# A change to a kernel

A Trainium2 kernel in raw Bass. Each change is traced through the code before it is run; then its result is given, and at the end why.

## The inputs

From the reference program:

~~~python
D_MODEL = 1024
BATCH = 1
SEQ = 256
DEPTH = 1
DEC_BATCH = 8
DEC_SEQ = 1
PAST_LEN = 2048
PAGE_SIZE = 128
N_META = 16
D_POOL = D_MODEL // 2
N_POOL_GROUPS = 4
POOL_GROUP = D_POOL // N_POOL_GROUPS
POOL_WINDOWS = (2, 4, 8, 16)
POOL_BUF = max(POOL_WINDOWS) - 1
D_CONV = D_MODEL // 2
CONV_WIDTH = 3
CONV_BUF = CONV_WIDTH - 1
D_IN_PROJ = D_POOL + 3 * D_CONV + 2 * D_MODEL
N_EXPERTS = 32
TOP_K = 4
D_FF = D_MODEL
SWIGLU_LIMIT = 7.0
SWIGLU_ALPHA = 1.702
MOE_BLOCK = 128
RMS_EPS = 1e-5
kernel_name = 'hybrid_pool_shortconv_moe_step'
_drawn_inputs = setup_inputs
def setup_inputs(seed: int = 0) -> dict:
    key = jax.random.key(seed)
    ks = jax.random.split(key, 24)
    n = jax.random.normal
    f32 = jnp.float32
    return {
        'x_prompt': n(ks[0], (BATCH, SEQ, D_MODEL), f32),
        'x_sample': n(ks[1], (DEC_BATCH, DEC_SEQ, D_MODEL), f32),
        'state_pool': n(ks[2], (DEPTH, DEC_BATCH, POOL_BUF, D_POOL), f32),
        'state_conv': n(ks[3], (DEPTH, DEC_BATCH, CONV_BUF, D_CONV), f32),
        'meta_tokens': n(ks[4], (N_META, D_MODEL), f32),
        'g_mix': 1.0 + 0.01 * n(ks[5], (DEPTH, D_MODEL), f32),
        'w_in': n(ks[6], (DEPTH, D_MODEL, D_IN_PROJ), f32) * D_MODEL ** -0.5,
        'w_pool_grp': n(ks[7], (DEPTH, N_POOL_GROUPS, POOL_GROUP, POOL_GROUP), f32) * POOL_GROUP ** -0.5,
        'pool_scale': 1.0 + 0.02 * n(ks[8], (DEPTH, D_POOL), f32),
        'w_pool_up': n(ks[9], (DEPTH, D_POOL, D_MODEL), f32) * D_POOL ** -0.5,
        'w_conv': n(ks[10], (DEPTH, CONV_WIDTH, D_CONV), f32) * CONV_WIDTH ** -0.5,
        'w_conv_out': n(ks[11], (DEPTH, D_CONV, D_MODEL), f32) * D_CONV ** -0.5,
        'w_o': n(ks[12], (DEPTH, D_MODEL, D_MODEL), f32) * D_MODEL ** -0.5,
        'g_ffn': 1.0 + 0.01 * n(ks[13], (DEPTH, D_MODEL), f32),
        'w_router': n(ks[14], (DEPTH, D_MODEL, N_EXPERTS), f32) * D_MODEL ** -0.5,
        'b_router': 0.01 * n(ks[15], (DEPTH, N_EXPERTS), f32),
        'w_gu': n(ks[16], (DEPTH, N_EXPERTS, D_MODEL, 2 * D_FF), f32) * D_MODEL ** -0.5,
        'b_gu': 0.01 * n(ks[17], (DEPTH, N_EXPERTS, 2 * D_FF), f32),
        'w_down': n(ks[18], (DEPTH, N_EXPERTS, D_FF, D_MODEL), f32) * D_FF ** -0.5,
        'b_down': 0.01 * n(ks[19], (DEPTH, N_EXPERTS, D_MODEL), f32),
        'g_final': 1.0 + 0.01 * n(ks[20], (D_MODEL,), f32),
    }
def setup_inputs(seed=0):
    import zlib
    import numpy as np
    out = dict(_drawn_inputs(seed))
    spreads = {}
    factors = {'b_gu': 8.0, 'b_down': 8.0, 'g_final': 5.868}
    for name, (base, spread) in spreads.items():
        noise = np.random.default_rng([zlib.crc32(name.encode()), seed]).standard_normal(out[name].shape)
        drawn = base * np.exp(spread * noise) if base else spread * noise
        out[name] = __import__('jax').numpy.asarray(drawn.astype(out[name].dtype))
    for name, factor in factors.items():
        out[name] = (out[name] * factor).astype(out[name].dtype)
    return out
~~~

## The kernel

This version passes the check below. Parts that the changes do not touch are left out, as marked.

~~~python
from contextlib import ExitStack
import concourse.bass as bass
from concourse import mybir
ALU = mybir.AluOpType
ACT = mybir.ActivationFunctionType
AXX = mybir.AxisListType.X
F32 = mybir.dt.float32
F32R = mybir.dt.float32r
BF16 = mybir.dt.bfloat16
I32 = mybir.dt.int32
U32 = mybir.dt.uint32
P = 128
D = 1024
KT = D // P
HALF = 512
CH = HALF // P
META, PROMPT, SAMPLE = 16, 256, 8
TOK = PROMPT + SAMPLE
COLS = META + TOK
NT = 3
WINDOWS = (2, 4, 8, 16)
PBUF, CBUF, CW = 15, 2, 3
E, TOPK = 32, 4
SLOTS = 64
ROUNDS = -(-TOK // SLOTS)
ITEMS = ROUNDS * E
LIMIT, ALPHA, EPS = 7.0, 1.702, 1e-5
PARTS_AT = (0, 32, 64)
ORDER = (2, 0, 1)
BD_AT = (32, 64, 96)
AHEAD = 4
HALVED = 5
WIN_SLOTS = 6
LAST_BANKS = (6, 0, 2)
# ... lines 35 to 41 stand in the diff
RANK_BANKS = (6, 4, 0)
COUNT_BANK = 7
TURN_BANKS = ((5, 6), (7, 0))
def build(nc, x_prompt, x_sample, state_pool, state_conv, meta_tokens, g_mix, w_in, w_pool_grp, pool_scale,
          w_pool_up, w_conv, w_conv_out, w_o, g_ffn, w_router, b_router, w_gu, b_gu, w_down, b_down, g_final,
          y_prompt, y_sample, new_pool_prompt, new_conv_prompt, new_pool_sample, new_conv_sample):
    with ExitStack() as ctx:
        def sb(name, shape, dt=F32):
            return ctx.enter_context(nc.sbuf_tensor(name, shape, dt))
        def sem(name):
            return ctx.enter_context(nc.semaphore(name))
        with nc.sbuf_tensor("win_low", [P, WIN_SLOTS, 2 * D], F32R) as win_low, \
                nc.sbuf_tensor("win_high", [P, 2, 2 * D], F32R) as win_high, \
                nc.sbuf_tensor("h_high", [P, KT, COLS], F32R) as h_high, \
                nc.sbuf_tensor("values", [P, 10880 - KT * COLS], F32), \
                nc.sbuf_tensor("cb_high", [P, CH, TOK], F32R) as cb_high, \
                nc.sbuf_tensor("pa_low", [P, CH, TOK], F32R) as pa_low, \
                nc.sbuf_tensor("cb_low", [P, CH, TOK], F32R) as cb_low, \
                nc.sbuf_tensor("between", [P, 14336 - 10880 - 3 * CH * TOK], F32), \
                nc.sbuf_tensor("pa_high", [P, CH, TOK], F32R) as pa_high, \
                nc.sbuf_tensor("end_of_ring", [P, 8 * 2 * D - 14336 - CH * TOK], F32), \
                nc.sbuf_tensor("h_low", [P, KT, COLS], F32R) as h_low, \
                nc.sbuf_tensor("rest_of_half", [P, CH * D - KT * COLS], F32), \
                nc.sbuf_tensor("pool_low", [P, CH, D], F32R) as pool_low:
            pass
        with nc.sbuf_tensor("first_slots", [P, 4, 2 * D], F32), \
                nc.sbuf_tensor("wo_high_1", [P, KT, HALF], F32R) as wo_high_1, \
                nc.sbuf_tensor("wo_low_1", [P, KT, HALF], F32R) as wo_low_1, \
                nc.sbuf_tensor("second_slots", [P, 7, 2 * D], F32), \
                nc.sbuf_tensor("m_low", [P, KT, PROMPT], F32R) as m_low, \
                nc.sbuf_tensor("wo_low_0", [P, KT, HALF], F32R) as wo_low_0, \
                nc.sbuf_tensor("wo_high_0", [P, KT, HALF], F32R) as wo_high_0:
            pass
        gu_ring = sb("gu_ring", [P, 2 * KT, 2 * D])
        down_ring = sb("down_ring", [P, KT, D])
        Y = sb("Y", [P, NT, D])
        with nc.sbuf_tensor("m_high", [P, 7, HALF], F32R) as m_high:
            pass
        XP = sb("XP", [P, 7, D], BF16)
        work = sb("work", [P, 2112])
        table = sb("table", [P, ITEMS + 2, 2 * NT])
        bias_gu = sb("bias_gu", [P, E, 2, CH, 2])
        ident = sb("ident", [P, P])
        slot_no = sb("slot_no", [P, 2 * SLOTS])
        pick = sb("pick", [P, NT, SLOTS], BF16)
        pick_first = sb("pick_first", [P, SLOTS])
        first_scale = sb("first_scale", [P, 1])
        pick_twice = sb("pick_twice", [P, NT, 2 * SLOTS])
        XgT = sb("XgT", [P, KT, SLOTS])
# ... lines 91 to 93 left out
        spread = sb("spread", [P, NT, P], F32R)
        spread_last = sb("spread_last", [P, NT, P], F32R)
        slot_gate = sb("slot_gate", [P, 1])
        slot_gate_last = sb("slot_gate_last", [P, 1])
        actT = sb("actT", [P, CH, 2, SLOTS])
# ... lines 99 to 104 stand in the diff
        cur = sb("cur", [P, NT])
        cur_back = sb("cur_back", [P, 2 * NT])
        stat = sb("stat", [P, 4, NT])
        more_sb = sb("more_sb", [P, 1], I32)
        PS = ctx.enter_context(nc.psum_tensor("PS", [P, 8, HALF], F32))
        hgu = work[:, 0:1024]
        sig = work[:, 1024:1536]
# ... lines 112 to 119 stand in the diff
        down_last = gu_ring[:, 0:4, :].rearrange("p s (k n) -> p (s k) n", k=2)
        g_fin_all = gu_ring[:, 4, 0:D]
        low = gu_ring[:, KT:2 * KT, :].rearrange("p k n -> p (k n)")
        uT = low[:, 2240:3360].rearrange("p (k t) -> p k t", t=COLS)
        cT = low[:, 3360:4480].rearrange("p (k t) -> p k t", t=COLS)
        bT = low[:, 4480:5536].rearrange("p (k t) -> p k t", t=TOK)
        cvT = low[:, 5536:6656].rearrange("p (k t) -> p k t", t=COLS)
        gatesT = low[:, 6656:10880].rearrange("p (k t) -> p k t", t=TOK)
        pmT = low[:, 10880:11936].rearrange("p (k t) -> p k t", t=TOK)
        paT = low[:, 11936:12992].rearrange("p (k t) -> p k t", t=TOK)
        cbT = low[:, 12992:14048].rearrange("p (k t) -> p k t", t=TOK)
        mT = low[:, 14336:16384].rearrange("p (k t) -> p k t", t=PROMPT)
        mT_samp = sb("mT_samp", [P, KT, SAMPLE])
        below = sb("below", [P, P])
        bgu_rows = low[:, 6656:6656 + HALF]
        pool_rows = low[0:SAMPLE * PBUF, 8704:9216]
        conv_rows = low[0:SAMPLE * CBUF, 9216:9728]
        param_rows = low[0:16, 9728:9856]
        g_mix_row = work[0:1, 0:D]
        one_row = work[0:1, D:D + P]
# ... lines 140 to 142 left out
        done_mark = sb("done_mark", [P, 1])
        eps = sb("eps", [P, 1])
        samp_second = sb("samp_second", [SAMPLE, D], BF16)
        XN1 = low[:, 10880:13952].rearrange("p (t n) -> p t n", t=NT)
        samp_stage = work[0:SAMPLE, 0:D]
        wr = sb("wr", [P, KT, E])
        br_all = sb("br_all", [P, E])
        bdown_rows = [Y[at:at + E, 2, :] for at in BD_AT]
        GT = [work[at:at + E, 1536:1536 + P] for at in BD_AT]
        rests = {(2, 0): rest_high[:], (2, 1): rest_low[:],
# ... lines 153 to 156 left out
        def route(where, n):
            at = taken[where]
# ... lines 159 to 161 left out
        ones = sb("ones", [P, P], BF16)
# ... lines 163 to 211 left out
        third_part = sem("third_part")
# ... lines 213 to 218 left out
        z_done = sem("z_done")
        z_kept = sem("z_kept")
        cv_done = sem("cv_done")
# ... lines 222 to 227 stand in the diff
        pa_ready = sem("pa_ready")
        branches = sem("branches")
        up_rounded = sem("up_rounded")
# ... lines 231 to 265 left out
        stored = sem("stored")
# ... lines 267 to 297 left out
        def h_pieces(h):
            return [h[:, 4 * q:4 * q + 4, META + P * t:META + P * t + P] for t in range(2) for q in range(2)] + \
                [h[:, :, COLS - SAMPLE:COLS], h[:, :, 0:META]]
        def turned_pieces():
# ... lines 302 to 307 stand in the diff
            elif n < 16:
                pe.wait_ge(cv_done, n - 11)
            else:
                pe.wait_ge(z_kept, n - 3)
        @block.sync
        def _(sp):
            sp.dma_start(g_mix_row, g_mix).then_inc(gmix_landed, 16)
            sp.dma_start(Y[:, 0, :], x_prompt[0, 0:P, :]).then_inc(x_landed[0], 16)
            def load_rows():
                for c in range(CH):
                    sp.dma_start(bgu_rows[E * c:E * c + E, :], b_gu[0, :, HALF * c:HALF * c + HALF]
# ... lines 319 to 335 left out
            def load_wo(h):
                sp.dma_start(wo_half[h], w_o[0].rearrange("(k p) n -> p k n", p=P)[:, :, HALF * h:HALF * h + HALF]
# ... lines 338 to 457 left out
            for t in range(2):
                sp.wait_ge(fin, t + 1)
                sp.dma_start(y_prompt[0, t * P:(t + 1) * P, :], Y[:, t, :]).then_inc(stored, 16)
            sp.wait_ge(fin, 3)
            sp.dma_start(y_sample[:, 0, :], Y[0:SAMPLE, 2, :]).then_inc(stored, 16)
            sp.wait_ge(stored, 16 * 9)
        @block.gpsimd
        def _(pool):
            nc.gpsimd.memset(ident[:], 0.0).then_inc(consts, 1)
# ... lines 467 to 487 left out
        def _(act):
            act.dma_start(Y[:, 1, :], x_prompt[0, P:2 * P, :]).then_inc(x_landed[1], 16)
            act.dma_start(Y[0:SAMPLE, 2, :], x_sample[:, 0, :]).then_inc(x_landed[2], 16)
            act.dma_start(Y[SAMPLE:SAMPLE + META, 2, :], meta_tokens).then_inc(x_landed[2], 16)
# ... lines 492 to 496 left out
            for t in range(NT):
                rows = slice(0, P if t < 2 else SAMPLE + META)
# ... lines 499 to 505 left out
            def round_half(half):
                act.wait_ge(win_landed[0], 16)
                nc.scalar.activation(by_chunk(win_high[:, 0, :], half), by_chunk(gu_ring[:, 0, :], half),
                                     ACT.Copy).then_inc(win_rounded, 1)
            def round_block(b):
# ... lines 511 to 513 left out
                nc.scalar.activation(win_high[:, b % 2, :], gu_ring[:, b % WIN_SLOTS, :],
                                     ACT.Copy).then_inc(win_rounded, 1)
            def round_up(half):
                act.wait_ge(up_landed, 16)
                nc.scalar.activation(pool_high[:, 2 * half:2 * half + 2, :], pool_up[:, 2 * half:2 * half + 2, :],
                                     ACT.Copy).then_inc(up_rounded, 1)
            def round_convout(half):
                act.wait_ge(convout_landed[half], 16)
# ... lines 522 to 530 stand in the diff
            for n, (high, turned) in enumerate(zip(h_pieces(h_high), turned_pieces())):
                act.wait_ge(x_turned, min(n + 1, 5))
                nc.scalar.activation(high, turned, ACT.Copy).then_inc(h_rounded, 1)
            round_half(1)
            round_block(1)
            act.dma_start(grp, w_pool_grp[0].rearrange("g c d -> c g d")).then_inc(grp_landed, 16)
            act.dma_start(new_pool_sample[0, :, 0:PBUF - 1, :], state_pool[0, :, 1:PBUF, :]).then_inc(stored, 16)
            act.dma_start(new_conv_sample[0, :, 0:CBUF - 1, :], state_conv[0, :, 1:CBUF, :]).then_inc(stored, 16)
            for b in range(NCHUNK // 2):
# ... lines 540 to 545 left out
                if b == 12:
                    round_up(0)
                    act.wait_ge(pa_ready, 4)
                    nc.scalar.activation(pa_high[:], paT, ACT.Copy).then_inc(pa_rounded, 1)
                if b == 13:
                    round_up(1)
                    nc.scalar.activation(cb_high[:], cbT, ACT.Copy).then_inc(cb_rounded, 1)
                if b == 15:
                    round_convout(1)
                if b == 4:
                    act.dma_start(wr[:].rearrange("p (m r) e -> p m r e", r=2),
                                  w_router[0].rearrange("(m p r) e -> p m r e", p=P, r=2)).then_inc(late_landed, 16)
# ... lines 558 to 576 stand in the diff
                nc.scalar.activation(wo_high[h][:, 4 * j:4 * j + 4, :], wo_half[h][:, 4 * j:4 * j + 4, :],
                                     ACT.Copy).then_inc(wo_rounded, 1)
            def round_m(k):
                act.wait_ge(summed, k + 1)
                nc.scalar.activation(m_high_of(k), mT[:, k, :].rearrange("p (t n) -> p t n", t=2),
                                     ACT.Copy).then_inc(m_rounded, 1)
# ... lines 583 to 586 left out
            round_m(1)
            round_wo(1, 0)
            round_m(2)
            round_m(3)
# ... lines 591 to 597 stand in the diff
                                     ACT.Copy).then_inc(samp_staged, 1)
            def root(n, t, squares):
                rows = slice(0, P if t < 2 else SAMPLE)
                sum_squares(t, rows, squares)
                act.wait_ge(meaned, n)
                nc.scalar.activation(stat[:, 2, t:t + 1], stat[:, 1, t:t + 1], ACT.Sqrt).then_inc(rooted, 1)
            def half_squares(n, t, h):
# ... lines 605 to 607 left out
                nc.scalar.activation(junk[rows, 0:HALF], Y[rows, t, HALF * h:HALF * h + HALF], ACT.Square,
# ... lines 609 to 614 left out
            def part(n, t, h):
                rows = slice(0, P if t < 2 else SAMPLE)
                cols = slice(HALF * h, HALF * h + HALF)
                dst = XP[:, t, cols] if t < 2 else XP[0:SAMPLE, 6, cols]
                nc.scalar.activation(dst, Y[rows, t, cols], ACT.Copy, scale=stat[rows, 3, t:t + 1]
                                     ).then_inc(first_part, 1)
            def next_part(n, t, h):
                rows = slice(0, P if t < 2 else SAMPLE)
                cols = slice(HALF * h, HALF * h + HALF)
                dst = XP[:, 2 + t, cols] if t < 2 else XP[PARTS_AT[1]:PARTS_AT[1] + SAMPLE, 6, cols]
                nc.scalar.activation(dst, rests[(t, h)][rows, :], ACT.Copy).then_inc(second_part, 1)
            def keep_turned(n, t, h):
                act.wait_ge(x2_turned, n + 1)
                if t < 2:
                    nc.scalar.activation(x2T[:, CH * h:CH * h + CH, P * t:P * t + P],
                                         PS[:, TURN_BANKS[t][h], :].rearrange("p (k t) -> p k t", k=CH),
                                         ACT.Copy).then_inc(x2_kept, 1)
                else:
                    nc.scalar.activation(x2T[:, :, 2 * P:TOK],
                                         PS[:, 4, 0:KT * SAMPLE].rearrange("p (k t) -> p k t", k=KT),
                                         ACT.Copy).then_inc(x2_kept, 1)
# ... lines 636 to 674 left out
            def back(i, way=spread, gate=slot_gate, bank=4):
                act.wait_ge(spread_turned, i + 1)
                nc.scalar.activation(way[:].rearrange("p t s -> p (t s)"), PS[:, bank, 0:NT * P],
                                     ACT.Copy).then_inc(spread_ready, 1)
                nc.scalar.activation(gate[:], PS[:, bank, NT * P:NT * P + 1], ACT.Copy).then_inc(spread_ready, 1)
            def high(i, gate=slot_gate, bank=4):
                act.wait_ge(down_used, 4 * i + 4)
                act.wait_ge(spread_ready, 2 * i + 2)
                nc.scalar.activation(y_high[:], PS[:, bank, :], ACT.Copy, scale=gate[:]).then_inc(high_ready, 1)
            def sigmoid(i):
                act.wait_ge(g_ready, i + 1)
                nc.scalar.activation(sig, hgu[:, 0:HALF], ACT.Sigmoid, scale=ALPHA).then_inc(sig_ready, 1)
            def keep_gate(i, first, before=0):
# ... lines 688 to 691 left out
                    act.wait_ge(act_ready, before + 1)
                nc.scalar.activation(hgu[:, 0:HALF], PS[:, 0, :], ACT.Copy).then_inc(gate_kept, 1)
                if not first:
                    back(before)
# ... lines 696 to 707 stand in the diff
            with act.Fori(0, more * E + (E - 3)) as m:
                item(m + 2, m + 1)
            last, before = more * E + (E - 1), more * E + (E - 2)
# ... lines 711 to 721 left out
        def _(pe):
            mm = nc.tensor.matmul
            pe.wait_ge(gmix_landed, 16)
            pe.wait_ge(dve, 1)
            for h in range(2):
                last = mm(PS[:, h, :], one_row, g_mix_row[:, HALF * h:HALF * h + HALF], start=True, stop=True)
            last.then_inc(gmix_spread, 1)
            pe.wait_ge(consts, 8)
            def warm(n):
                for _ in range(n):
                    mm(PS[:, 2, 0:P], ident[:], ident[:], start=True, stop=True)
            warm(WARM[0])
            for t in range(NT):
                pe.wait_ge(normed, 1 + t)
                rows = P if t < 2 else SAMPLE + META
                for k in range(KT):
                    out = PS[:, 4 + 2 * t + k // 4, P * (k % 4):P * (k % 4) + P] if t < 2 else \
                        PS[:, 3, rows * k:rows * k + rows]
                    last = nc.tensor.transpose(out, XN1[0:rows, t, P * k:P * k + P], ident[0:rows, 0:rows])
# ... lines 741 to 743 left out
            def turn_small_rows():
                pe.wait_ge(rows_landed, 144)
                nc.tensor.transpose(PS[:, 4, 8:24], param_rows, ident[0:16, 0:16])
                by_r = gffn_rows.rearrange("m (p r) -> m r p", r=2)
                for q in range(2):
                    last = nc.tensor.transpose(PS[:, 4, 24:32].rearrange("p (m r) -> p r m", r=2)[:, q, :], by_r[:, q, :],
                                               ident[0:CH, 0:CH])
                last.then_inc(rows_turned, 1)
                for j in range(CH):
                    last = nc.tensor.transpose(PS[:, 5, P * j:P * j + P],
                                               bgu_rows.rearrange("e (p j) -> e j p", j=CH)[:, j, :], ident[:])
                last.then_inc(rows_turned, 1)
                n = SAMPLE * PBUF
                for c in range(CH):
                    last = nc.tensor.transpose(PS[:, 6, n * c:n * c + n], pool_rows[:, P * c:P * c + P], ident[0:n, 0:n])
                last.then_inc(rows_turned, 1)
                n = SAMPLE * CBUF
                for c in range(CH):
# ... lines 762 to 768 stand in the diff
                if n >= 4:
                    z_evacuated(pe, n - 4)
                w_high, w_low = (part.rearrange("p (k n) -> p k n", k=KT)
                                 for part in (win_high[:, b % 2, :], win_low[:, b % WIN_SLOTS, :]))
                parts = ((w_high, h_high), (w_high, h_low), (w_low, h_high))
                def product(k, part, first, final):
                    w, h = parts[part]
                    return mm(PS[:, n % 4, 0:COLS - lo], w[:, k, P * (n % 2):P * (n % 2) + P], h[:, k, lo:COLS],
# ... lines 777 to 784 left out
                else:
                    pe.wait_ge(win_ready, b + 2)
                    for k in range(KT):
# ... lines 788 to 806 stand in the diff
                        mm(PS[:, 4 + g, 0:TOK], grp[:, g, :], pmT[:, g, :], start=True, stop=True
                           ).then_inc(grp_done, 1)
            def branch(n, m, of, weights, values):
                parts = tuple(zip(weights, values))
                for k in range(CH):
                    for part, (w, x) in enumerate(parts):
                        last = mm(PS[:, 4 + n % 4, 0:TOK], of(w, k, m), x[:, k, :],
# ... lines 814 to 833 left out
            def out_highs(t, h, ks=range(KT)):
                for k in ks:
                    pe.wait_ge(wo_rounded, 2 * h + k // 4 + 1)
                    pe.wait_ge(m_rounded, k + 1)
                    mm(PS[:, 2 * t + h, :], m_high_of(k)[:, t, :], wo_high[h][:, k, :], start=(k == 0), stop=False)
                    pe.wait_ge(m_split, k + 1)
                    last = mm(PS[:, 2 * t + h, :], m_low[:, k, P * t:P * t + P], wo_high[h][:, k, :],
                              start=False, stop=False)
                return last
            def out_lows(t, h, ks=range(KT)):
                for k in ks:
                    pe.wait_ge(wo_split, 2 * h + k // 4 + 1)
                    last = mm(PS[:, 2 * t + h, :], m_high_of(k)[:, t, :], wo_low[h][:, k, :], start=False,
# ... lines 847 to 853 left out
            def turn_samples():
                for k in range(KT):
                    last = nc.tensor.transpose(PS[:, 4, SAMPLE * k:SAMPLE * k + SAMPLE], by_row(SAMPLE, 2, k),
                                               ident[0:SAMPLE, 0:SAMPLE])
                last.then_inc(x2_turned, 1)
            def turn_rows(t, h):
                for k in range(CH):
                    last = nc.tensor.transpose(PS[:, TURN_BANKS[t][h], P * k:P * k + P], by_row(P, t, CH * h + k),
                                               ident[:])
                last.then_inc(x2_turned, 1)
            def route_rows(t, ks=range(KT)):
                rows = P if t < 2 else SAMPLE
                for k in ks:
                    last = mm(PS[0:rows, LOGIT_BANKS[t], E * t:E * t + E], x2T[:, k, P * t:P * t + rows], wr[:, k, :],
                              start=(k == 0), stop=(k == KT - 1))
                if ks[-1] == KT - 1:
# ... lines 870 to 875 stand in the diff
            pe.wait_ge(z_kept, 28)
            out_highs(0, 0)
            pe.wait_ge(mixed, 8)
            for h in range(2):
                pe.wait_ge(wo_landed[h], 16)
            for k in range(KT):
                for q in range(4):
                    last = mm(PS[32 * q:32 * q + SAMPLE, 4, 0:256], mT_samp[:, k, :],
# ... lines 884 to 914 left out
            count(0, ones[:], 2, True, False)
            count(0, below_small[:], 0, False, True).then_inc(ranks, 1)
            count(1, ones[:], 2, True, False)
            count(1, ones[:], 0, False, False)
# ... lines 919 to 924 stand in the diff
            def gather_parts(k, parts, first, final):
                m, q = divmod(k, 2)
                for n, (part, t) in enumerate(parts):
                    last = mm(PS[:, 5, SLOTS * k:SLOTS * k + SLOTS],
                              XP[:, part, 2 * P * m:2 * P * m + 2 * P].rearrange("t (p r) -> t r p", r=2)[:, q, :],
                              pick[:, t, :], start=(first and n == 0), stop=(final and n == len(parts) - 1))
                return last
            pe.wait_ge(third_part, 4)
            pe.wait_ge(pick_early, 2)
            for k in range(KT):
                gather_parts(k, ((0, 0), (2, 0), (4, 0), (6, 2)), k == 0, False)
            pe.wait_ge(mask_ready, 3)
            count(1, below_small[:], 1, False, True).then_inc(ranks, 1)
            for n, t in enumerate(ORDER):
                last = count(3, ones[:], t, n == 0, n == NT - 1)
            last.then_inc(counted, 1)
            fill(FILL[1])
            pe.wait_ge(pick_ready, 1)
            for k in range(KT):
                last = mm(PS[:, 5, SLOTS * k:SLOTS * k + SLOTS], by_row(P, 1, k), pick_first[:], start=False,
                          stop=(k == KT - 1))
            last.then_inc(gathered, 1)
            fill(FILL[2])
            def turn_gates():
                pe.wait_ge(mask_ready, 4)
                for t in range(NT):
                    rows = P if t < 2 else SAMPLE
                    last = nc.tensor.transpose(PS[0:E, 4, P * t:P * t + rows], G[0:rows, t, :], ident[0:rows, 0:rows])
                last.then_inc(gt_turned, 1)
# ... lines 954 to 957 left out
            def scatter(t, way=spread, bank=6, bias=False):
                halves = [(h, slice(SLOTS * h, SLOTS * h + SLOTS)) for h in range(2)]
                if bias:
                    for h, _ in halves:
                        mm(PS[:, bank + h, :], GT[t], bdown_rows[t][:, HALF * h:HALF * h + HALF],
                           start=True, stop=False)
                for h, rows in halves:
                    mm(PS[:, bank + h, :], way[rows, t, :], y_high[rows, :], start=not bias, stop=False)
                for h, rows in halves:
                    last = mm(PS[:, bank + h, :], way[rows, t, :], y_low[rows, :], start=False, stop=True)
# ... lines 968 to 973 left out
            def gate_up(i, u, landed, two_before, bias=None):
                pe.wait_ge(xg_ready, i + 1)
                for k in range(KT):
# ... lines 977 to 980 left out
                    for b in range(2):
                        for h in range(2):
                            last = mm(PS[SLOTS * h:SLOTS * h + SLOTS, b, :], XgT[:, k, :],
# ... lines 984 to 1035 left out
            pe.wait_ge(third_part, 6)
# ... lines 1037 to 1065 left out
        def _(v):
            tt, ts, stt = nc.vector.tensor_tensor, nc.vector.tensor_scalar, nc.vector.scalar_tensor_tensor
# ... lines 1068 to 1093 left out
            def rstd(n, tiles):
                ts(stat[:, 1, tiles], stat[:, 0, tiles], 1.0 / D, EPS, ALU.mult, ALU.add).then_inc(meaned, 1)
# ... lines 1096 to 1098 left out
            for t in range(NT):
# ... lines 1100 to 1104 left out
                stt(XN1[rows, t, :], Y[rows, t, :], stat[rows, 3, t:t + 1], g_mix_all[rows, :], ALU.mult,
                    ALU.mult).then_inc(normed, 1)
# ... lines 1107 to 1112 left out
            def low_block(b):
                v.wait_ge(win_rounded, b + 1)
                tt(win_low[:, b % WIN_SLOTS, :], gu_ring[:, b % WIN_SLOTS, :],
                   win_high[:, b % 2, :].bitcast(F32), ALU.subtract).then_inc(win_ready, 1)
            for n, (turned, high, rest) in enumerate(zip(turned_pieces(), h_pieces(h_high), h_pieces(h_low))):
                v.wait_ge(h_rounded, n + 1 if n < 4 else 6)
                tt(rest, turned, high.bitcast(F32), ALU.subtract).then_inc(h_ready, 1)
# ... lines 1120 to 1122 left out
            def up_rest(half):
                v.wait_ge(up_rounded, half + 1)
                rows = slice(2 * half, 2 * half + 2)
                tt(pool_low[:, rows, :], pool_up[:, rows, :], pool_high[:, rows, :].bitcast(F32), ALU.subtract
                   ).then_inc(up_split, 1)
            def convout_rest(half):
                v.wait_ge(convout_rounded, half + 1)
                tt(conv_low[:, half, :], conv_out[:, half, :], conv_high[:, half, :].bitcast(F32), ALU.subtract
                   ).then_inc(convout_split, 1)
            end = META + PROMPT
            def pooling(g, w):
                src, span, bufs = uT[:, g, :], 1, [scr_a, scr_b]
                while span < w:
                    dst = bufs[0]
                    lo = 2 * span - 1
                    step(tt(dst[:, lo:end], src[:, lo:end], src[:, lo - span:end - span], ALU.add))
                    src, span, bufs = dst, 2 * span, bufs[::-1]
                step(stt(pmT[:, g, 0:PROMPT], src[:, META:end], 1.0 / w, uT[:, g, META:end], ALU.mult,
                         ALU.subtract))
                step(nc.vector.tensor_reduce(scr_a[:, 0:SAMPLE], poolT[:, g, :, PBUF + 1 - w:PBUF], AXX, ALU.add))
                step(tt(scr_a[:, 0:SAMPLE], scr_a[:, 0:SAMPLE], uT[:, g, end:COLS], ALU.add))
                stt(pmT[:, g, PROMPT:TOK], scr_a[:, 0:SAMPLE], 1.0 / w, uT[:, g, end:COLS], ALU.mult,
                    ALU.subtract).then_inc(pm_ready, 1)
# ... lines 1146 to 1152 stand in the diff
                acc, accs = scr_a[:, 0:PROMPT], scr_a[:, PROMPT:TOK]
                cv = cvT[:, c, :]
                mark(ts(acc, cv[:, META - 2:end - 2], tap[0], None, ALU.mult))
                step(ts(accs, convT[:, c, :, 0], tap[0], None, ALU.mult))
                mark(stt(acc, cv[:, META - 1:end - 1], tap[1], acc, ALU.mult, ALU.add))
                step(stt(accs, convT[:, c, :, 1], tap[1], accs, ALU.mult, ALU.add))
                mark(stt(acc, cv[:, META:end], tap[2], acc, ALU.mult, ALU.add))
                step(stt(accs, cv[:, end:COLS], tap[2], accs, ALU.mult, ALU.add))
                tt(cbT[:, c, :], scr_a[:, 0:TOK], bT[:, c, :], ALU.mult).then_inc(cb_ready, 1)
                v.wait_ge(cb_ready, c + 1)
            for b in range(NCHUNK // 2):
                if b + 2 < NCHUNK // 2:
                    low_block(b + 2)
                if b == 2:
                    keep_small_rows()
                    v.wait_ge(z_kept, 4)
                    v.wait_ge(rows_kept, 5)
                if 2 <= b < 6:
                    pooling(b - 2, WINDOWS[b - 2])
                if b in (6, 7):
# ... lines 1173 to 1178 stand in the diff
                    for g in range(CH):
                        v.wait_ge(grp_done, g + 1)
                        ts(paT[:, g, :], PS[:, 4 + g, 0:TOK], params[:, 8 + g:9 + g], None, ALU.mult
                           ).then_inc(pa_ready, 1)
                    up_rest(0)
                if b == 13:
                    v.wait_ge(pa_rounded, 1)
                    tt(pa_low[:], paT, pa_high[:].bitcast(F32), ALU.subtract).then_inc(pa_split, 1)
                    up_rest(1)
                    v.wait_ge(cb_rounded, 1)
                    tt(cb_low[:], cbT, cb_high[:].bitcast(F32), ALU.subtract).then_inc(cb_split, 1)
            v.wait_ge(z_kept, 28)
            for m in range(KT):
                v.wait_ge(pooled, m + 1)
                tt(gatesT[:, m, :], PS[:, 4 + m % 4, 0:TOK], gatesT[:, m, :], ALU.mult).then_inc(gated, 1)
                if m in (1, 3):
                    convout_rest(m // 2)
            for m in range(KT):
                v.wait_ge(branches, m + 1)
                v.wait_ge(gated, m + 1)
                step(tt(scr_a[:, 0:TOK], PS[:, 4 + m % 4, 0:TOK], gatesT[:, KT + m, :], ALU.mult))
                tt(mT[:, m, :], gatesT[:, m, 0:PROMPT], scr_a[:, 0:PROMPT], ALU.add).then_inc(summed, 1)
                tt(mT_samp[:, m, :], gatesT[:, m, PROMPT:TOK], scr_a[:, PROMPT:TOK], ALU.add).then_inc(mixed, 1)
                v.wait_ge(mixed, m + 1)
            mark(nc.vector.memset(ones[:], 1.0))
# ... lines 1204 to 1213 left out
            tt(wr[:], wr[:], g_ffn_cols.unsqueeze(2).to_broadcast([P, KT, E]), ALU.mult).then_inc(wr_ready, 1)
# ... lines 1215 to 1221 left out
            def residual(t, h):
                if t < 2:
                    v.wait_ge(wo_done, 2 * h + t + 2)
                    cols = slice(HALF * h, HALF * h + HALF)
                    tt(Y[:, t, cols], PS[:, 2 * t + h, :], Y[:, t, cols], ALU.add).then_inc(resid, 1)
                else:
                    v.wait_ge(samp_staged, 4)
                    tt(Y[0:SAMPLE, 2, :], samp_stage, Y[0:SAMPLE, 2, :], ALU.add).then_inc(resid, 1)
            def half_mean(n, t):
                rows = slice(0, P if t < 2 else SAMPLE)
                v.wait_ge(squared, NT + (1, 3, 4)[n])
                ts(stat[rows, 1, t:t + 1], stat[rows, 0, t:t + 1], 1.0 / D, EPS, ALU.mult, ALU.add).then_inc(meaned, 1)
# ... lines 1234 to 1238 left out
            def keep_rest(n, t, h):
                rows = slice(0, P if t < 2 else SAMPLE)
                cols = slice(HALF * h, HALF * h + HALF)
# ... lines 1242 to 1245 left out
            def keep_third(n, t, h):
                rows = slice(0, P if t < 2 else SAMPLE)
                cols = slice(HALF * h, HALF * h + HALF)
                v.wait_ge(second_part, n + 1)
                v.wait_ge(first_rest, n + 1)
                if t < 2:
                    tt(XP[:, 4 + t, cols], rests[(t, h)], XP[:, 2 + t, cols], ALU.subtract).then_inc(third_part, 1)
                else:
                    step(nc.vector.tensor_copy(samp_second[:, cols], XP[PARTS_AT[1]:PARTS_AT[1] + SAMPLE, 6, cols]))
                    tt(XP[PARTS_AT[2]:PARTS_AT[2] + SAMPLE, 6, cols], rests[(t, h)][rows, :], samp_second[:, cols],
                       ALU.subtract).then_inc(third_part, 1)
# ... lines 1257 to 1312 left out
            tt(first_scale[:], mask_small[:, 1, 0:1], stat[:, 3, 1:2], ALU.mult).then_inc(scale_ready, 1)
            v.wait_ge(scale_ready, 1)
            v.wait_ge(ranks, 3)
            stt(pick_first[:], slot_no[:, 0:SLOTS], PS[:, RANK_BANKS[1], E:E + 1],
                first_scale[:].to_broadcast([P, SLOTS]), ALU.is_equal, ALU.mult).then_inc(pick_ready, 1)
            def keep_gathered(count):
                v.wait_ge(gathered, count)
                tt(XgT[:], PS[:, 5, :].rearrange("p (k s) -> p k s", k=KT),
                   g_ffn_cols.unsqueeze(2).to_broadcast([P, KT, SLOTS]), ALU.mult).then_inc(xg_ready, 1)
            tt(ex, logits[:, :, 0:E], sought[:, :, 0:1].to_broadcast([P, NT, E]), ALU.subtract).then_inc(shifted, 1)
# ... lines 1323 to 1358 left out
            tt(G, ex, exs.unsqueeze(2).to_broadcast([P, NT, E]), ALU.mult).then_inc(mask_ready, 1)
# ... lines 1360 to 1387 left out
            def swiglu(i, e, acts=actT[:]):
# ... lines 1389 to 1398 left out
                stt(up, up, 1.0, gate, ALU.add, ALU.mult).then_inc(gu_product, 1)
                v.wait_ge(gu_product, i + 1)
                v.wait_ge(sig_ready, i + 1)
                tt(acts.rearrange("p j h s -> p (j h s)"), up, sig, ALU.mult).then_inc(act_ready, 1)
# ... lines 1403 to 1442 left out
            for t in range(NT):
# ... lines 1444 to 1446 left out
                stt(Y[rows, t, :], Y[rows, t, :], stat[rows, 3, t:t + 1], g_fin_all[rows, :], ALU.mult,
                    ALU.mult).then_inc(fin, 1)
# ... lines 1449 to 1470 left out
~~~

## The check

Each version is built for the chip and then run in the instruction-level simulator with its race detector on. The run must end, and the outputs must be finite and agree with the reference within bounds. A version can fail by a data race, a semaphore race, a deadlock, NaN or inf, wrong values, a read of memory that it has not written, or a refusal by the build. The simulator fills memory that was never written with NaN and refuses most reads of bytes that still belong to an earlier tile.

## Change 1, to the kernel above

~~~diff
--- before.py
+++ after.py
@@ -35,7 +35,9 @@
 NCHUNK = 32
 WARM = (8, 2, 2, 2)
 EW = E + 8 - TOPK
-FILL = (3, 2, 3)
+FILL = (0, 2, 3)
+TAILS = PBUF + CBUF + 2 * SAMPLE
+NEAR = META - CBUF
 MARK = -1e38
 GONE = -3e38
 LOGIT_BANKS = (1, 2, 4)
@@ -99,6 +101,7 @@
         with nc.sbuf_tensor("rest_high", [P, HALF], F32) as rest_high, \
                 nc.sbuf_tensor("rest_low", [P, HALF], F32) as rest_low:
             pass
+        tail_rows = rest_high
         y_high = sb("y_high", [P, HALF], F32R)
         y_low = sb("y_low", [P, HALF], F32R)
         params = sb("params", [P, 32])
@@ -112,8 +115,8 @@
         act_last = work[:, HALF:2 * HALF].rearrange("p (j h s) -> p j h s", j=CH, h=2)
         poolT = work[:, 0:480].rearrange("p (c b r) -> p c b r", c=CH, r=PBUF)
         convT = work[:, 480:544].rearrange("p (c b r) -> p c b r", c=CH, r=CBUF)
-        tail_u = work[:, 544:1056]
-        tail_cv = work[:, 1056:1568]
+        tails = sb("tails", [P, CH, TAILS])
+        u_cols, cv_cols = tails[:, :, 0:PBUF + SAMPLE], tails[:, :, PBUF + SAMPLE:TAILS]
         scr_a = work[:, 1568:1840]
         scr_b = work[:, 1840:2112]
         x2T = work[:, 0:KT * TOK].rearrange("p (k t) -> p k t", t=TOK)
@@ -222,6 +225,7 @@
         dve = sem("dve")
         cb_ready = sem("cb_ready")
         pm_ready = sem("pm_ready")
+        tails_aside = sem("tails_aside")
         tails_turned = sem("tails_turned")
         tails_kept = sem("tails_kept")
         grp_done = sem("grp_done")
@@ -302,6 +306,8 @@
             last = PS[:, 3, 0:KT * (SAMPLE + META)].rearrange("p (k t) -> p k t", k=KT)
             return [PS[:, 4 + q, :].rearrange("p (k t) -> p k t", k=CH) for q in range(4)] + \
                 [last[:, :, 0:SAMPLE], last[:, :, SAMPLE:SAMPLE + META]]
+        def first_column(n):
+            return (0, NEAR, META, NEAR)[n // 4] if n < 16 else META
         def z_evacuated(pe, n):
             if n < 12:
                 pe.wait_ge(z_kept, n + 1)
@@ -522,9 +528,10 @@
                 nc.scalar.activation(conv_high[:, half, :], conv_out[:, half, :], ACT.Copy).then_inc(convout_rounded, 1)
             def keep_z(n):
                 if n < 12:
-                    dst, cols = ((uT, COLS), (cT, COLS), (bT, TOK))[n // 4]
+                    dst = (uT, cT[:, :, NEAR:COLS], bT)[n // 4]
                     act.wait_ge(z_done, n + 1)
-                    nc.scalar.activation(dst[:, n % 4, :], PS[:, n % 4, 0:cols], ACT.Copy).then_inc(z_kept, 1)
+                    nc.scalar.activation(dst[:, n % 4, :], PS[:, n % 4, 0:COLS - first_column(n)],
+                                         ACT.Copy).then_inc(z_kept, 1)
                 elif n >= 16:
                     act.wait_ge(z_done, n + 1)
                     nc.scalar.activation(gatesT[:, n - 16, :], PS[:, n % 4, 0:TOK], ACT.Sigmoid).then_inc(z_kept, 1)
@@ -558,19 +565,6 @@
                     act.dma_start(br_all[:], b_router.to_broadcast([P, E])).then_inc(late_landed, 16)
                     for rows in bdown_rows:
                         act.dma_start(rows, b_down[0]).then_inc(late_landed, 16)
-                if b == 10:
-                    act.wait_ge(tails_turned, 2)
-                    nc.scalar.activation(tail_u[0:PBUF + SAMPLE, :], PS[0:PBUF + SAMPLE, 5, :],
-                                         ACT.Copy).then_inc(tails_kept, 1)
-                    nc.scalar.activation(tail_cv[0:CBUF + SAMPLE, :], PS[0:CBUF + SAMPLE, 6, :],
-                                         ACT.Copy).then_inc(tails_kept, 1)
-                    act.wait_ge(tails_kept, 2)
-                    act.dma_start(new_pool_prompt[0, 0], tail_u[0:PBUF, :]).then_inc(stored, 16)
-                    act.dma_start(new_pool_sample[0, :, PBUF - 1, :], tail_u[PBUF:PBUF + SAMPLE, :]
-                                  ).then_inc(stored, 16)
-                    act.dma_start(new_conv_prompt[0, 0], tail_cv[0:CBUF, :]).then_inc(stored, 16)
-                    act.dma_start(new_conv_sample[0, :, CBUF - 1, :], tail_cv[CBUF:CBUF + SAMPLE, :]
-                                  ).then_inc(stored, 16)
             nc.scalar.preload_act_table(ACT.Sqrt)
             def round_wo(h, j):
                 act.wait_ge(wo_landed[h], 16)
@@ -591,7 +585,6 @@
             round_wo(1, 1)
             for k in range(4, KT):
                 round_m(k)
-            act.wait_ge(stored, 16 * 6)
             act.wait_ge(wo_done, 1)
             for q in range(4):
                 nc.scalar.activation(samp_stage[:, 256 * q:256 * q + 256], PS[32 * q:32 * q + SAMPLE, 4, 0:256],
@@ -696,12 +689,22 @@
             def item(i, before):
                 keep_gate(i, False, before)
                 high(before)
+            act.wait_ge(tails_turned, 1)
+            act.wait_ge(third_part, 6)
+            nc.scalar.activation(tail_rows[0:TAILS, :], PS[0:TAILS, 3, :], ACT.Copy).then_inc(tails_kept, 1)
+            act.wait_ge(tails_kept, 1)
+            at = PBUF + SAMPLE
+            act.dma_start(new_pool_prompt[0, 0], tail_rows[0:PBUF, :]).then_inc(stored, 16)
+            act.dma_start(new_pool_sample[0, :, PBUF - 1, :], tail_rows[PBUF:at, :]).then_inc(stored, 16)
+            act.dma_start(new_conv_prompt[0, 0], tail_rows[at:at + CBUF, :]).then_inc(stored, 16)
+            act.dma_start(new_conv_sample[0, :, CBUF - 1, :], tail_rows[at + CBUF:TAILS, :]).then_inc(stored, 16)
             keep_gate(0, True)
             act.wait_ge(gt_turned, 1)
             act.wait_ge(gt_kept, 1)
             for t in range(NT):
                 cols = P if t < 2 else SAMPLE
                 nc.scalar.activation(GT[t][:, 0:cols], PS[0:E, 4, P * t:P * t + cols], ACT.Copy).then_inc(gt_kept, 1)
+            act.wait_ge(stored, 16 * 6)
             item(1, 0)
             act.wait_ge(more_ready, 1)
             more = act.value_load(more_sb[0:1, 0:1], min_val=0, max_val=ROUNDS - 1)
@@ -762,7 +765,7 @@
                     last = nc.tensor.transpose(PS[:, 7, n * c:n * c + n], conv_rows[:, P * c:P * c + P], ident[0:n, 0:n])
                 last.then_inc(rows_turned, 1)
             for n in range(NCHUNK):
-                lo = 0 if n < 8 or 12 <= n < 16 else META
+                lo = first_column(n)
                 b = n // 2
                 if n == 4:
                     turn_small_rows()
@@ -788,19 +791,8 @@
                         for part in range(3):
                             last = product(k, part, k == 0 and part == 0, k == KT - 1 and part == 2)
                 last.then_inc(z_done, 1)
-                if n == 19:
-                    pe.wait_ge(cv_done, 4)
+                if n == 23:
                     pe.wait_ge(rows_kept, 5)
-                    for c in range(CH):
-                        last = nc.tensor.transpose(PS[0:PBUF + SAMPLE, 5, P * c:P * c + P],
-                                                   uT[:, c, COLS - SAMPLE - PBUF:COLS], ident[:])
-                    last.then_inc(tails_turned, 1)
-                    for c in range(CH):
-                        last = nc.tensor.transpose(PS[0:CBUF + SAMPLE, 6, P * c:P * c + P],
-                                                   cvT[:, c, COLS - SAMPLE - CBUF:COLS], ident[:])
-                    last.then_inc(tails_turned, 1)
-                if n == 23:
-                    pe.wait_ge(tails_kept, 2)
                     pe.wait_ge(pm_ready, 4)
                     pe.wait_ge(grp_landed, 16)
                     for g in range(CH):
@@ -870,6 +862,11 @@
                     last.then_inc(logits_done, 1)
             def count(at, lhsT, t, start, stop):
                 return mm(PS[:, RANK_BANKS[at] if at < NT else COUNT_BANK, E * at:E * at + E], lhsT, mask_small[:, t, :], start=start, stop=stop)
+            def turn_tails():
+                pe.wait_ge(tails_aside, 2)
+                for c in range(CH):
+                    last = nc.tensor.transpose(PS[0:TAILS, 3, P * c:P * c + P], tails[:, c, :], ident[:])
+                last.then_inc(tails_turned, 1)
             def fill(n):
                 for _ in range(n):
                     mm(PS[:, 3, :], ones[:], XP[:, 0, 0:HALF], start=True, stop=True)
@@ -919,6 +916,7 @@
             pe.wait_ge(pick_early, 1)
             pe.wait_ge(resid, 5)
             turn_rows(1, 1)
+            turn_tails()
             fill(FILL[0])
             pe.wait_ge(x2_kept, 5)
             route_rows(1, range(4, 8))
@@ -1146,7 +1144,7 @@
                 v.wait_ge(pm_ready, g + 1)
             def gated_value(c):
                 v.wait_ge(z_done, 13 + c)
-                tt(cvT[:, c, :], PS[:, c, 0:COLS], cT[:, c, :], ALU.mult).then_inc(cv_done, 1)
+                tt(cvT[:, c, NEAR:COLS], PS[:, c, 0:COLS - NEAR], cT[:, c, NEAR:COLS], ALU.mult).then_inc(cv_done, 1)
             def convolution(c):
                 v.wait_ge(cv_done, c + 1)
                 tap = [params[:, 12 + 4 * k + c:13 + 4 * k + c] for k in range(CW)]
@@ -1173,6 +1171,10 @@
                     v.wait_ge(z_kept, 12)
                     gated_value(2 * (b - 6))
                     gated_value(2 * (b - 6) + 1)
+                if b == 7:
+                    v.wait_ge(cv_done, 4)
+                    nc.vector.tensor_copy(u_cols, uT[:, :, COLS - SAMPLE - PBUF:COLS]).then_inc(tails_aside, 1)
+                    nc.vector.tensor_copy(cv_cols, cvT[:, :, COLS - SAMPLE - CBUF:COLS]).then_inc(tails_aside, 1)
                 if 8 <= b < 12:
                     convolution(b - 8)
                 if b == 12:
~~~

### Trace

1. The diff in order:
   - `FILL` becomes (0, 2, 3); `TAILS` = 15+2+16 = 33; `NEAR` = 14.
   - `tail_rows = rest_high` is a new alias.
   - `tail_u` and `tail_cv` in `work` go. `tails` [128, 4, 33] comes, with views `u_cols` and `cv_cols`.
   - Semaphore `tails_aside` is added.
   - `first_column(n)` is added. `keep_z` copies fewer columns from banks n%4, and `cT` is filled from 14 up.
   - The ACT block at b == 10 goes: the copies of banks 5 and 6 and four DMAs on `stored`.
   - The wait `stored` 96 moves from before `samp_stage` to before `item(1, 0)`.
   - ACT gains a copy of PS[0:33, 3, :] into `tail_rows` and four DMAs.
   - PE projections start at `first_column(n)`. The transposes after n == 19 go, and n == 23 waits `rows_kept` in place of `tails_kept`.
   - `turn_tails` is added, into bank 3, after `turn_rows(1, 1)`.
   - `gated_value` starts at column 14, and DVE gains two copies at b == 7.

2. Column bounds. For n = 0..3 `lo` is 0 and the width 280. For n = 4..7 it is 14 and 266, written into `cT[:, :, 14:280]`, also 266 wide. For n = 8..11 it is 16 and 264, the width of `bT`. For n = 12..15 it is 14, and `gated_value` reads PS[:, c, 0:266] against `cT[:, c, 14:280]`. For n = 16..31 it is 16 and 264, matching `PS[:, n % 4, 0:TOK]`. All widths agree.

3. Does anything read `cvT` below column 14, which is no longer written? `convolution` reads `META - 2` = 14 up to 270, then 15 up, then 16 up. The tails read COLS - 10 = 270 to 280. Nothing printed goes below 14, so the suspicion falls.

4. The new DVE copies. `u_cols` is 23 wide from `uT[:, :, 257:280]`, and `cv_cols` is 10 wide from 270:280. `v.wait_ge(z_kept, 12)` at b == 7 covers uT, and `v.wait_ge(cv_done, 4)` covers all four chunks of cvT. Each increments `tails_aside`, reaching 2, which `turn_tails` waits for. `tails` is written whole, 23 + 10 = 33 columns, before PE reads it. In the transposed rows 0:15 are pool prompt, 15:23 pool sample, 23:25 conv prompt and 25:33 conv sample, matching the DMA slices.

5. Removed waits. At n == 23 the pooling products use banks 4 to 7. The old `tails_kept` wait protected banks 5 and 6 from the ACT copies, which are gone. The small-row transposes in banks 4 to 7 are covered by `rows_kept` 5, which remains. No deadlock arises: `tails_kept` is now awaited only by ACT, one line after its own increment.

6. `tail_rows` shares bytes with `rest_high`, which is `rests[(2, 0)]`, and with the later `y_high`. `keep_third` on DVE is the last printed reader of `rest_high`; the ACT copy waits `third_part` 6. The first write of `y_high` is in `high(0)` inside `item(1, 0)`, after `stored` 96. The increments before it are 2 state DMAs plus 4 tail DMAs = 6 × 16 = 96, and the three output stores come only after `fin`. The final 144 = 9 × 16 still adds up. This alias is ordered.

7. Space. `tails` adds 4 × 33 × 4 = 528 bytes per partition. Several allocations are in omitted lines, so the total cannot be formed.

8. Bank 3 on the writing side. `turn_tails` writes PS[0:33, 3, 0:512] in four 128-column transposes. Could it hit a pending residual read of bank 3, in `residual(1, 1)`? `pe.wait_ge(resid, 5)` precedes `turn_rows(1, 1)` and covers the five residual pieces. The entry side holds.

9. Bank 3 after the transposes. Who writes it next, and is the ACT read before that? `fill(n)` is `mm(PS[:, 3, :], ones[:], XP[:, 0, 0:HALF], start=True, stop=True)`, covering all 128 partitions and all 512 columns of bank 3. `FILL[0]` = 0, so the call directly after `turn_tails` does nothing. `FILL[1]` = 2 and `FILL[2]` = 3 remain, so five matmuls overwrite the rows the transposes left.

10. What orders those with ACT's `PS[0:TAILS, 3, :]` read? PE's path to `fill(FILL[1])` shows waits `x2_kept` 5, `third_part` 4, `pick_early` 2 and `mask_ready` 3, and before `fill(FILL[2])` `pick_ready` 1. None is `tails_kept`, the only semaphore the ACT copy increments. The ACT copy itself waits `tails_turned` 1 and `third_part` 6.

11. Could an indirect chain close it? ACT's next increments after the copy, apart from `tails_kept`, are `stored` from its DMAs and `gate_kept` from `keep_gate(0, True)`. `stored` is awaited by ACT and at SP's end in the printed lines. `gate_kept` comes after a copy of PS bank 0, whose first gate product `gate_up` makes after `xg_ready`, which needs `gathered`. `gathered` is incremented after `fill(FILL[1])` on the same in-order PE stream. So no later ACT event can release those first fills. The diff adds no DVE wait on `tails_kept` either.

12. Sample run: `tails_turned` becomes 1 and PE goes on with routing, counts and gathering while `third_part` is 4. When `mask_ready` reaches 3 the two fills write bank 3; ACT may be waiting for `third_part` 6. If the fill comes first, the copy takes column sums of XP instead of the tails. If they overlap, the same bank and quadrants 0 and 1 are touched by TensorE and ScalarE, which the Trainium skill's page "PSUM — Partial Sum Buffer" says is a `PSUM_COLLISION`, not an arbitrated stall. The fills were harmless before because nothing printed read bank 3 after them.

13. Weighing. The column arithmetic, the copies, the alias and the `stored` counts hold. The bank 3 read by ACT is unordered with the three fills of `FILL[2]`. That lack of order exists on every schedule; wrong pool and conv tails are a possible consequence, but the race detector should meet the unordered pair first. The forecast is a data race on PSUM bank 3.

Verdict before the run: it fails with a data race (chance of passing: 5 in 100).

### Result

The version failed with a data race.

~~~text
PsumBankConflict: PSUM bank conflict (core 0): Activation READ(PS) and the earlier PE WRITE(PS) both use PSUM bank 3, partitions 0-31, and nothing orders them: the earlier instruction is PE instruction #1253 and engine Activation is only synchronized with PE instructions through #1250.
Prior Instruction I-2595 :  PE Matmult out=[dt.float32@PS_set+1536:[[4096, 128], [1, 512]]] in=[dt.bfloat16@XP_set:[[7168, 128], [1, 512]], dt.bfloat16@ones_set:[[128, 128], [1, 128]]] start_tensor_calc=True stop_tensor_calc=True tile_size=(128, 128) tile_position=(0, 0) 
Current Instruction I-938 : ACT Activation wait:S[third_part]>=6 out=[dt.float32@rest_high_set:[[512, 33], [1, 512]]] in=[dt.float32@PS_set+1536:[[4096, 33], [1, 512]], 0, 1, 0] func=ActivationFunctionType.Copy  update:S[tails_kept]++1
~~~

## Trying a fix

Steps 9 and 10 found it: prior I-2595, PE #1253, is a `fill` matmul on bank 3; current I-938 is ACT's tail copy, synchronized only through PE #1250. The transposes must follow the last fill; making PE wait for `tails_kept` could deadlock behind `third_part` 6.

~~~diff
--- before.py
+++ after.py
@@ -917,5 +917,4 @@
             pe.wait_ge(resid, 5)
             turn_rows(1, 1)
-            turn_tails()
             fill(FILL[0])
             pe.wait_ge(x2_kept, 5)
@@ -944,4 +943,5 @@
             last.then_inc(gathered, 1)
             fill(FILL[2])
+            turn_tails()
             def turn_gates():
                 pe.wait_ge(mask_ready, 4)
~~~

All fills now precede the transposes on PE, so `tails_turned` covers them and bank 3 holds the tails. ACT waits longer, but `keep_gate(0, True)` already needed `gathered`, so no cycle is expected. `tails` has its own bytes, and counts and space are unchanged. The risk is a left-out write to bank 3 before the copy, though the first down product likely depends on `gate_kept`, which follows it. Chance of passing: 87 in 100.

The patched version passed the check.

The pass bears out the order of fills, transposes and copy in the simulator; the patched version was not run on a chip. The patch cures the fault and keeps the change, but gives up the early turn: `turn_tails()` now waits behind `pick_ready` and the gather. The transposes did not have to follow the last fill: a wait that orders the fills after ACT's copy would also meet the rule, where it closes no cycle. That a wait on `tails_kept` could deadlock, and that `keep_gate(0, True)` and the first down product come late enough, partly rest on left-out lines.

## Why change 1 failed

The rule that decides is the message's: accesses of two engines to one PSUM bank and quadrant must be ordered. Before the change the fills were harmless to the tails, which were turned into banks 5 and 6 and guarded there by `tails_kept`.

A chip could be harmed too. Fills that finish first replace the tails by column sums of `XP`, and overlapping accesses raise `PSUM_COLLISION` and mostly give wrong reads, by the PSUM page.

The trace in hindsight. Steps 9 to 11 decided it for the three fills of `FILL[2]`. The message shows the order where the fill precedes the copy. Recounted: `TAILS` 15 + 2 + 16 = 33, the tail slices 257:280 and 270:280, and six stores making 96 and nine making 144 all hold. Step 7 leaves the space total open because allocations are left out; the program reached the race detector, so the build did not refuse it. Step 6 rests on printed readers of `rest_high` only; the patched version keeps that alias and passed.

To carry over. When a result is moved into a part of a PSUM bank that other matmuls also write, dummy warming ones included, check that every such matmul issued after the result is written waits for the other engine's copy, directly or through a chain.
